# A change to a kernel

A Trainium2 kernel in raw Bass. Each change is traced through the code before it is run; then its result is given, and at the end why.

## The inputs

From the reference program:

~~~python
D_MODEL = 1024
BATCH = 1
SEQ = 1024
DEPTH = 1
GRID_W = 64
N_MEM = 256
HEAD_DIM = 64
NA_HEADS = 8
NA_WIDTH = NA_HEADS * HEAD_DIM
NA_KH = 8
NA_KW = 16
RW_HEADS = 4
RW_WIDTH = RW_HEADS * HEAD_DIM
RW_LORA_W = 64
RW_LORA_A = 64
RW_LORA_G = 128
RW_PROJ = 3 * RW_WIDTH + 2 * RW_LORA_W + 2 * RW_LORA_A + RW_LORA_G
MEM_HEADS = 4
MEM_WIDTH = MEM_HEADS * HEAD_DIM
D_MIX = NA_WIDTH + RW_WIDTH + MEM_WIDTH
P_IN = 3 * NA_WIDTH + RW_PROJ + MEM_WIDTH
MOE_GROUPS = 4
MOE_EXPERTS_PER_GROUP = 4
MOE_EXPERTS = MOE_GROUPS * MOE_EXPERTS_PER_GROUP
MOE_TOP_K = 2
MOE_D_FF = 512
MOE_BLOCK = 128
RMS_EPS = 1e-6
RW_GN_EPS = 64e-5
kernel_name = 'hybrid_natten_rwkv7_hmoe_encoder'
~~~

The reference program's inputs, by name, type and shape:

~~~text
x: float32 [1, 1024, 1024]
mem: float32 [1, 256, 1024]
attn_norm_w: float32 [1, 1024]
w_in: float32 [1, 1024, 2944]
na_q_norm_w: float32 [1, 64]
na_k_norm_w: float32 [1, 64]
na_rpb: float32 [1, 8, 15, 31]
rw_mu_prev: float32 [1, 1152]
rw_mu_next: float32 [1, 1152]
rw_w0: float32 [1, 2, 256]
rw_w2: float32 [1, 2, 64, 256]
rw_a0: float32 [1, 2, 256]
rw_a2: float32 [1, 2, 64, 256]
rw_g2: float32 [1, 128, 256]
rw_k_k: float32 [1, 256]
rw_k_a: float32 [1, 256]
rw_r_k: float32 [1, 4, 64]
rw_ln_w: float32 [1, 256]
rw_ln_b: float32 [1, 256]
mem_norm_w: float32 [1, 1024]
w_mem_kv: float32 [1, 1024, 512]
mem_q_norm_w: float32 [1, 64]
mem_k_norm_w: float32 [1, 64]
w_out: float32 [1, 1024, 1024]
ffn_norm_w: float32 [1, 1024]
moe_w_group: float32 [1, 1024, 4]
moe_b_group: float32 [1, 4]
moe_w_expert: float32 [1, 1024, 16]
moe_b_expert: float32 [1, 16]
moe_w_gate: float32 [1, 16, 1024, 512]
moe_w_up: float32 [1, 16, 1024, 512]
moe_w_down: float32 [1, 16, 512, 1024]
~~~

## The kernel

This version passes the check below. Parts that the changes do not touch are left out, as marked.

~~~python
from contextlib import ExitStack
import math
import concourse.bass as bass
from concourse import mybir
F32 = mybir.dt.float32
I32 = mybir.dt.int32
ALU = mybir.AluOpType
ACT = mybir.ActivationFunctionType
AX = mybir.AxisListType
ds = bass.ds
P = 128
D = 1024
KD = D // P
SEQ = 1024
TT = SEQ // P
# ... lines 16 to 20 left out
NA_PAIRS = 4
# ... lines 22 to 25 left out
CHUNK = 64
NCH = SEQ // CHUNK
NEG = -1.0e30
NG, NE, FF = 4, 16, 512
KF = FF // P
SURE = 2 * SEQ // P
ROW = 64
NOV = 32
TURN = 6
TURNS = -(-NOV // TURN)
GU_SETS = 3
COLS = P // ROW
OVERS = (SEQ - P) // ROW
SLOTS = 1024
ENTRY = 8
HALF_READ, HALF_WRITE, WEIGHT, ROW_READ, ROW_WRITE = 0, 1, 2, 6, 7
NEXT_HALF = 3
EXPERTS = [NE // NG * g + i for i in range(NE // NG) for g in range(NG)]
# ... lines 44 to 89 left out
UNITS = [(d, p) for d in range(2) for p in range(RW_PAIRS)]
HALVES = [(h, half) for h in range(2) for half in range(2)]
SIDE = 32
def step_chunk(i, d):
    return i if d == 0 else NCH - 1 - i
def bias_background(pool, s, filled):
    neg = s.inp["neg_fill"].rearrange("c d k -> c (d k)")
# ... lines 97 to 107 left out
def bias_columns(eng, s, v, placed):
    rpb = s.inp["na_rpb"]
# ... lines 110 to 137 left out
def projection(nc, s):
    with ExitStack() as c:
        def sb(name, shape):
            return c.enter_context(nc.sbuf_tensor("pj_" + name, shape, F32))
        def sem(name):
            return c.enter_context(nc.semaphore("pj_" + name))
# ... lines 144 to 155 left out
        squared, sum_ready, std_ready, normed, own = (sem(n) for n in ("squared", "sum", "std", "normed", "own"))
# ... lines 157 to 167 left out
        block = c.enter_context(nc.Block())
# ... lines 169 to 213 left out
        def _(pool):
            pool.wait_ge(row_normed, NORM_TILES)
            assert bias_background(pool, s, bias_filled) == BIAS_FILLS
            for p in range(RW_PAIRS):
                pool.wait_ge(kk_ready, p + 1)
                for d in range(2):
                    pool.wait_ge(taken, (9 if p else 5) + d)
                    if p:
                        pool.wait_ge(round_done, 11 + d)
                        pool.wait_ge(stored[d], 16)
                    pool.tensor_tensor(unit[d][:, :, 2, :], chunks(kk(p)), chunks(a[d]), ALU.mult).then_inc(b_ready, 1)
                for d in range(2):
                    j = 2 * p + d
                    pool.wait_ge(b_ready, j + 1)
                    pool.wait_ge(exped, j + 1)
                    pool.wait_ge(bonus_ready, p + 1)
                    for f in (2, 3):
                        pool.tensor_tensor(unit[d][:, :, f, :], unit[d][:, :, f, :], chunks(cum[d]), ALU.mult).then_inc(unit_ready, 1)
                    pool.wait_ge(unit_ready, 2 * j + 2)
                    pool.wait_ge(scaled, 2 * j + 2)
                    pool.dma_start(s.p_dram[2 * d + p].rearrange("c p k -> p c k"), unit[d][:, :, :, :].rearrange("p c f t -> p c (f t)"))\
                        .then_inc(stored[d], 16)
            for d in range(2):
                pool.wait_ge(stored[d], 32)
        @block.sync
        def _(sp):
# ... lines 240 to 258 left out
            sp.dma_start(kv_w, s.inp["w_mem_kv"].rearrange("(k p) n -> p k n", p=P)).then_inc(kv_in, 16)
            for n in range(MEM_TILES + 2, NORM_TILES):
                load_rows(n)
            for t, col in enumerate(ORDER[:PLAIN_TILES]):
# ... lines 263 to 265 left out
                if t == 1:
                    sp.dma_start(w2, s.inp["rw_w2"].rearrange("d k n -> (d k) n")).then_inc(lora_in, 16)
                    sp.dma_start(a2, s.inp["rw_a2"].rearrange("d k n -> (d k) n")).then_inc(lora_in, 16)
                    sp.dma_start(g2, s.inp["rw_g2"]).then_inc(lora_in, 16)
# ... lines 270 to 299 left out
        def _(pe):
# ... lines 301 to 338 left out
            def turn_values(p, part):
                begin()
                for k in range(8):
                    tok = slice((part * 8 + k) * CHUNK, (part * 8 + k + 1) * CHUNK)
# ... lines 343 to 363 left out
            def item_sums(t):
                n, rows, _ = item(t)
# ... lines 366 to 385 left out
            for t, half in [(0, 0), (1, 0), (0, 1), (1, 1), *((t, half) for t in range(2, C_ALL) for half in range(2))]:
# ... lines 387 to 397 left out
                if t < 2:
                    pe.wait_ge(row_stored, NORM_TILES if half else HALF_READY)
                    if t == 1:
                        pe.wait_ge(values_out if half else keys_out, 2)
# ... lines 402 to 445 left out
        def _(act):
# ... lines 447 to 493 left out
            for t, col in enumerate(ORDER):
                if item(t) is not None:
                    n, rows, _ = item(t)
# ... lines 497 to 514 left out
                if item(t) is not None:
                    n, rows, _ = item(t)
# ... lines 517 to 580 left out
        def _(dve):
# ... lines 582 to 753 left out
def attention(nc, s):
    with ExitStack() as c:
        def sb(name, shape):
            return c.enter_context(nc.sbuf_tensor(f"at_{name}", shape, F32))
        def sem(name):
            return c.enter_context(nc.semaphore(f"at_{name}"))
        widest = [key_count(MID, R) for R in range(2)]
        padded = [-(-w // HALF_P) * HALF_P for w in widest]
        tables = [sb(f"table{v}", [P, NA_PAIRS, sum(key_count(v, R) for R in range(2))]) for v in range(3)]
# ... lines 763 to 780 left out
        block = c.enter_context(nc.Block())
# ... lines 782 to 799 left out
        def _(sp):
            for i in range(2):
                load_products(sp, s, i)
            sp.wait_ge(s.ring_zeroed, 1)
            for i in range(2):
                load_inverses(sp, s, i)
            n = 0
            for v in (LEFT, RIGHT, MID):
                at = 0
                for R in range(2):
                    keys = key_count(v, R)
                    src = s.bias_dram[v, R].rearrange("(j a) q n -> a q j n", a=2)
                    for h in range(2):
                        p0 = slot(R, h) * HALF_P
                        n += 1
                        sp.wait_ge(scored, n)
                        sp.dma_start(tables[v][p0:p0 + HALF_P, :, at:at + keys], src[h]).then_inc(table_in[v], 16)
                    at += keys
        @block.gpsimd
        def _(pool):
            pool.memset(s.ring[:, :, :, :], 0.0).then_inc(s.ring_zeroed, 1)
            pool.memset(nothing[:, :], 0.0).then_inc(zeroed, 1)
            for R in range(2):
                pool.memset(pr_near[R][:, :, :], 0.0).then_inc(zeroed, 1)
            pool.wait_ge(s.values_stored, 64)
            for i, t in enumerate(COLUMN_ORDER):
                for m, n in enumerate(values(i)):
                    rows = P if m < 4 else HALF_P
                    if i < V_SLOTS:
                        pool.wait_ge(summed, 1 + 4 * i + m)
                    else:
                        pool.wait_ge(summed, len(MEMORY_STEPS) + (i - V_SLOTS + 1) * NA_PAIRS + min(m, NA_PAIRS - 1))
                    pool.indirect_dma_start(out=vring[i % V_SLOTS * 5 + m][0:rows, :], out_offset=None, in_=s.v_dram,
                                            in_offset=bass.IndirectOffsetOnAxis(ap=s.key_rows[0:rows, n:n + 1], axis=0)).then_inc(s.v_in[i % V_SLOTS], 16)
        @block.tensor
        def _(pe):
# ... lines 836 to 854 left out
            def turn(k):
# ... lines 856 to 889 left out
            for x in range(N + 3):
                if x < N:
                    scores(x)
                if 2 <= x < N + 2:
                    turn(x - 2)
                if x >= 3:
                    weigh(x - 3)
        @block.vector
        def _(dve):
# ... lines 899 to 901 left out
            def bias(k):
# ... lines 903 to 906 left out
                for R in range(2):
# ... lines 908 to 911 left out
                    table = nothing[:, :] if mem else tables[kind(t)][:, j, at:at + n]
# ... lines 913 to 940 left out
        @block.scalar
        def _(act):
            for x in range(N + 2):
                if x < N:
                    for R in range(2):
                        act.wait_ge(biased, 2 * x + R + 1)
                        if x >= 3 and R == 0:
                            act.wait_ge(turned, x - 2)
                        n = keys_of(x, R)
                        act.activation(pr(x, R)[:, x % 3, 0:n], ssb[R][:, x % 2, 0:n], ACT.Exp, bias=nm[:, x % 2, R:R + 1], scale=-1.0,
                                       accum_out=rs[:, x % 3, R:R + 1]).then_inc(exped, 1)
                if x >= 2:
                    k = x - 2
                    act.wait_ge(turned, k + 1)
                    if k >= 2:
                        act.wait_ge(summed, k - 1)
                    cols = BASE[1] + -(-pieces(k, 1) // 2) * HALF_P
                    act.activation(ptb[:, k % 2, :, 0:cols], ps_t[:, :, 0:cols], ACT.Copy).then_inc(pt_ready, 1)
def load_products(sp, s, i):
    for d in range(2):
        src = bass.AP(s.p_dram.tensor, (2 * d * NCH + step_chunk(i, d)) * P * 4 * CHUNK, [[4 * CHUNK, P], [NCH * P * 4 * CHUNK, 2], [1, 4 * CHUNK]])
        sp.dma_start(s.units[i % 3][:, 2 * d:2 * d + 2, :, :].rearrange("p n f t -> p n (f t)"), src).then_inc(s.unit_in[i % 3], 16)
def load_inverses(sp, s, i):
    for q, (h, half) in enumerate(HALVES):
        for d in range(2):
            matrix = ((d * 2 + h) * NCH + step_chunk(i, d)) * 2 + half
            src = bass.AP(s.t_dram.tensor, matrix * SIDE * SIDE, [[SIDE, SIDE], [P * SIDE * SIDE, 2], [1, SIDE]])
            sp.dma_start(s.ring[q * SIDE:(q + 1) * SIDE, i % 4, 2 * d:2 * d + 2, half * SIDE:(half + 1) * SIDE], src).then_inc(s.ring_in[i % 4], 16)
HEADS = [(0, HD), (HD, P)]
def scan(nc, s):
    NU = len(UNITS)
    with ExitStack() as c:
        def sb(name, shape):
            return c.enter_context(nc.sbuf_tensor("sc_" + name, shape, F32))
        def sem(name):
            return c.enter_context(nc.semaphore("sc_" + name))
# ... lines 977 to 979 left out
        lm = room[:, 0:12 * NU * HD].rearrange("p (b n f v) -> p b n f v", b=2, n=NU, f=6)
        room = s.wd[1].rearrange("p k n -> p (k n)")
        wu, st, stp, sq = (room[:, a * HD:b * HD] for a, b in ((0, 4 * NU), (4 * NU, 5 * NU), (5 * NU, 6 * NU), (6 * NU, 6 * NU + 4 * RW_PAIRS)))
        wu = wu.rearrange("p (n f v) -> p n f v", n=NU, f=4)
        st, stp = (t.rearrange("p (n v) -> p n v", n=NU) for t in (st, stp))
        sq = s.sq = sq.rearrange("p (b a n v) -> p b a n v", b=2, a=2, n=RW_PAIRS)
        moment = s.moment
        ps = c.enter_context(nc.psum_tensor("sc_ps", [P, NU, 2, 512], F32))
        W, FIRST, LOW, U, Y, STATE = (HD * n for n in range(6))
        prods, masked, pre_scaled = (sem(n) for n in ("products", "masked", "pre_scaled"))
        w_sum, w_out, first_sum, first_out, low_sum, low_out, u_sum, u_out, y_sum, y_out, s_out = (
            sem(n) for n in ("w_sum", "w_out", "first_sum", "first_out", "low_sum", "low_out", "u_sum", "u_out", "y_sum", "y_out", "s_out"))
        y_summed, y_centred, y_squared, y_spread, y_rooted, y_inverted, y_scaled = (
            sem("y_" + n) for n in ("summed", "centred", "squared", "spread", "rooted", "inverted", "scaled"))
        def final_y(i):
            return yb[:, NCH - 1 - i:i + 1:2 * i + 1 - NCH, :, :]
        nc.all_engine_barrier()
        block = c.enter_context(nc.Block())
# ... lines 998 to 1014 stand in the diff
                load_products(sp, s, i)
# ... lines 1016 to 1025 stand in the diff
                if n == 0:
                    pe.wait_ge(s.unit_in[i % 3], 32 * (i // 3 + 1))
                f = s.units[i % 3]
                if i:
                    pe.wait_ge(masked, (i - 1) * NU + n + 1)
# ... lines 1031 to 1038 left out
            for n in range(NU):
                products(0, n)
            for i in range(NCH):
                f, t_inv, b = s.units[i % 3], s.ring[:, i % 4], i % 2
                for n, (d, p) in enumerate(UNITS):
                    at, ch = i * NU + n, step_chunk(i, d)
                    pe.wait_ge(masked, at + 1)
                    pe.wait_ge(s_out, at + 1)
                    if i:
                        pe.wait_ge(y_out, at - NU + 1)
# ... lines 1049 to 1053 left out
                if i + 1 < NCH:
                    products(i + 1, 0)
                pe.wait_ge(s.ring_in[i % 4], 128 * (i // 4 + 1))
                for n in range(NU):
                    at = i * NU + n
                    pe.wait_ge(w_out, at + 1)
# ... lines 1060 to 1062 left out
                if i + 1 < NCH:
                    products(i + 1, 1)
                for n in range(NU):
                    at = i * NU + n
# ... lines 1067 to 1069 left out
                    mm.then_inc(low_sum, 1)
                if i + 1 < NCH:
                    products(i + 1, 2)
                for n in range(NU):
                    at = i * NU + n
# ... lines 1075 to 1078 left out
                if i + 1 < NCH:
                    products(i + 1, 3)
                for n, (d, p) in enumerate(UNITS):
                    at, ch = i * NU + n, step_chunk(i, d)
# ... lines 1083 to 1089 left out
                    mm.then_inc(y_sum, 1)
        @block.vector
        def _(dve):
            def mask(i, n):
                at = i * NU + n
                dve.wait_ge(prods, at + 1)
                if i >= 2:
                    dve.wait_ge(y_sum, at - 2 * NU + 1)
                dve.tensor_tensor(lm[:, i % 2, n, :, :].rearrange("p f c -> p (f c)"), ps[:, n, 0, 0:6 * HD], s.l_mask[UNITS[n][0]], ALU.mult).then_inc(masked, 1)
            def centre(i):
                at = i - FINAL + 1
                dve.wait_ge(y_out, NU * (i + 1))
# ... lines 1102 to 1105 left out
                for side, ch in enumerate((NCH - 1 - i, i)):
# ... lines 1107 to 1123 left out
            def statistics(i):
                if i - 3 >= FINAL:
                    scale(i - 3)
                if FINAL <= i - 2 < NCH:
                    spread(i - 2)
                if FINAL <= i - 1 < NCH:
                    centre(i - 1)
            dve.memset(st[:, :, :], 0.0).then_inc(s_out, NU)
            for n in range(NU):
                mask(0, n)
            for i in range(NCH):
                statistics(i)
                if i + 1 < NCH:
                    mask(i + 1, 0)
                    mask(i + 1, 1)
                for n in range(NU):
                    at = i * NU + n
                    dve.wait_ge(low_sum, at + 1)
                    dve.tensor_tensor(wu[:, n, 2, :], ps[:, n, 1, LOW:LOW + HD], wu[:, n, 0, :], ALU.add).then_inc(low_out, 1)
                if i + 1 < NCH:
                    mask(i + 1, 2)
                    mask(i + 1, 3)
                for n, (d, p) in enumerate(UNITS):
                    at, ch = i * NU + n, step_chunk(i, d)
                    dve.wait_ge(y_sum, at + 1)
# ... lines 1149 to 1151 left out
                    if i < NCH // 2:
# ... lines 1153 to 1155 left out
        @block.scalar
        def _(act):
            def square(i):
                at = i - FINAL + 1
                act.wait_ge(y_centred, 2 * at)
                if at > 2:
                    act.wait_ge(y_spread, at - 2)
                act.activation(sq[:, i % 2], final_y(i), ACT.Square).then_inc(y_squared, 1)
            def root(i):
                at = i - FINAL + 1
                act.wait_ge(y_spread, at)
                if at > 3:
                    act.wait_ge(y_inverted, at - 3)
                act.activation(moment[:, i % 3, ROOT], moment[:, i % 3, VAR], ACT.Sqrt, bias=s.gn_eps, scale=1.0 / HD).then_inc(y_rooted, 1)
            def statistics(i):
                if FINAL <= i - 2 < NCH:
                    root(i - 2)
                if FINAL <= i - 1 < NCH:
                    square(i - 1)
            for i in range(NCH):
                for n, (d, p) in enumerate(UNITS):
                    act.wait_ge(s_out, i * NU + n + 1)
                    act.activation(stp[:, n, :], st[:, n, :], ACT.Copy, scale=s.ec[:, n, step_chunk(i, d):step_chunk(i, d) + 1]).then_inc(pre_scaled, 1)
                    act.wait_ge(w_sum, i * NU + n + 1)
                    act.activation(wu[:, n, 0, :], ps[:, n, 1, W:W + HD], ACT.Copy).then_inc(w_out, 1)
                for n in range(NU):
                    act.wait_ge(first_sum, i * NU + n + 1)
                    act.activation(wu[:, n, 1, :], ps[:, n, 1, FIRST:FIRST + HD], ACT.Copy, scale=-1.0).then_inc(first_out, 1)
                for n in range(NU):
                    act.wait_ge(u_sum, i * NU + n + 1)
                    act.activation(wu[:, n, 3, :], ps[:, n, 1, U:U + HD], ACT.Copy, scale=-1.0).then_inc(u_out, 1)
                statistics(i)
MEAN, VAR, ROOT, RATE = range(4)
FINAL = NCH // 2
ATTENTION, RWKV = (0, 1, 2, 3, 6, 7), (4, 5)
EARLY = 2
def out_products(pe, s, t, half, chunks):
    for k in chunks:
        mm = pe.matmul(s.ps_out[:, t % 2, half * 512:(half + 1) * 512], s.mixT[:, k, t * P:(t + 1) * P],
                       s.w_out[:, k, half * 512:(half + 1) * 512], start=(k == ATTENTION[0]), stop=(k == RWKV[-1]))
    return mm
def rwkv_out(nc, s):
    with ExitStack() as c:
        def sem(name):
            return c.enter_context(nc.semaphore("ro_" + name))
# ... lines 1201 to 1204 left out
            sem(n) for n in ("summed", "centred", "squared", "spread", "rooted", "inverted", "scaled"))
        LAST = NCH - 1
        def final_y(i):
# ... lines 1208 to 1213 stand in the diff
                for i in range(NCH):
                    for p0, p1 in HEADS:
                        mm = pe.matmul(pair_ps[p][p0:p1, i * CHUNK:(i + 1) * CHUNK], yb[p0:p1, i, p, :], s.fold[p0:p1, :], start=True, stop=True)
                mm.then_inc(turned, 1)
            def bonus_sums(p):
                pe.wait_ge(stored, p + 1)
# ... lines 1220 to 1226 stand in the diff
                turn(p)
            out_products(pe, s, 0, 1, ATTENTION)
            bonus_sums(0)
            out_products(pe, s, 1, 0, ATTENTION)
            bonus_sums(1)
            out_products(pe, s, 1, 1, ATTENTION)
        @block.scalar
        def _(act):
            act.wait_ge(centred, 2)
            act.activation(s.sq[:, LAST % 2], final_y(LAST), ACT.Square).then_inc(squared, 1)
            for n, i in enumerate((LAST - 1, LAST)):
                act.wait_ge(spread, n + 1)
                act.activation(s.moment[:, i % 3, ROOT], s.moment[:, i % 3, VAR], ACT.Sqrt, bias=s.gn_eps, scale=1.0 / HD).then_inc(rooted, 1)
            for p in range(RW_PAIRS):
                act.wait_ge(turned, p + 1)
                act.activation(yt[:, p, :], pair_ps[p][:, :], ACT.Identity, scale=s.par("ln_w", 2)[:, p:p + 1], bias=s.par("ln_b", 2)[:, p:p + 1]).then_inc(stored, 1)
        @block.vector
        def _(dve):
            def scale(i, count):
                dve.reciprocal(s.moment[:, i % 3, RATE], s.moment[:, i % 3, ROOT]).then_inc(inverted, 1)
                dve.wait_ge(inverted, count)
                dve.tensor_tensor(final_y(i), final_y(i), s.moment[:, i % 3, RATE].unsqueeze(3).to_broadcast([P, 2, RW_PAIRS, HD]), ALU.mult).then_inc(scaled, 1)
            dve.tensor_reduce(s.moment[:, LAST % 3, MEAN], final_y(LAST), AX.X, ALU.add).then_inc(summed, 1)
            dve.wait_ge(summed, 1)
            for side, ch in enumerate((0, LAST)):
                dve.scalar_tensor_tensor(out=yb[:, ch], in0=s.moment[:, LAST % 3, MEAN, side].unsqueeze(2).to_broadcast([P, RW_PAIRS, HD]), scalar=-1.0 / HD,
                                         in1=yb[:, ch], op0=ALU.mult, op1=ALU.add).then_inc(centred, 1)
            dve.tensor_reduce(s.moment[:, (LAST - 1) % 3, VAR], s.sq[:, (LAST - 1) % 2], AX.X, ALU.add).then_inc(spread, 1)
            scale(LAST - 2, 1)
            dve.wait_ge(squared, 1)
            dve.tensor_reduce(s.moment[:, LAST % 3, VAR], s.sq[:, LAST % 2], AX.X, ALU.add).then_inc(spread, 1)
            dve.wait_ge(rooted, 1)
            scale(LAST - 1, 2)
            dve.wait_ge(rooted, 2)
            dve.wait_ge(centred, 2)
            scale(LAST, 3)
            for p in range(RW_PAIRS):
                v = s.proj[:, S_V + p, :]
                dve.wait_ge(bonus, p + 1)
                dve.tensor_tensor(v, pair_ps[p][:, :], v, ALU.mult).then_inc(with_v, 1)
                dve.wait_ge(with_v, p + 1)
                dve.wait_ge(stored, p + 1)
                dve.tensor_tensor(yt[:, p, :], yt[:, p, :], v, ALU.add).then_inc(joined, 1)
                dve.wait_ge(joined, p + 1)
                dve.tensor_tensor(s.mixT[:, 4 + p, :], yt[:, p, :], s.mixT[:, 4 + p, :], ALU.mult)
# ... lines 1272 to 1277 left out
def out_projection_router(nc, s):
    with ExitStack() as c:
        def sb(name, shape, dt=F32):
            return c.enter_context(nc.sbuf_tensor("op_" + name, shape, dt))
        def sem(name):
            return c.enter_context(nc.semaphore("op_" + name))
# ... lines 1284 to 1286 left out
        wr = s.proj[:, C_ALL - 1, 0:KD * (NG + NE)].rearrange("p (k n) -> p k n", k=KD)
        br = sb("br", [P, NG + NE])
        st = sb("st", [P, 2, 4])
        lg = sb("lg", [P, TT, NG + NE])
# ... lines 1291 to 1308 left out
        step, zeroed, cleared, tok_ready = (sem(n) for n in ("step", "zeroed", "cleared", "tok"))
        shifted, group_exp, second_peak, second_exp, stacked, ranked, placed, scattered = (
            sem(n) for n in ("shifted", "group_exp", "second_peak", "second_exp", "stacked", "ranked", "placed", "scattered"))
        block = c.enter_context(nc.Block())
        tok = s.tok_dram.rearrange("(g i r) c -> i r g c", g=NG, i=NE // NG)
        out_rows = s.out.rearrange("o (t p) n -> t p (o n)", p=P)
        iota4, iota16 = s.iota[:, 0:4], s.iota[:, 0:NE]
        @block.sync
        def _(sp):
            sp.dma_start(wf[:, :], s.inp["ffn_norm_w"].to_broadcast([P, D])).then_inc(router_in, 16)
            sp.dma_start(wr[:, :, 0:NG], s.inp["moe_w_group"].rearrange("(p k) n -> p k n", p=P)).then_inc(router_in, 16)
            sp.dma_start(wr[:, :, NG:], s.inp["moe_w_expert"].rearrange("(p k) n -> p k n", p=P)).then_inc(router_in, 16)
            sp.dma_start(br[:, 0:NG], s.inp["moe_b_group"].to_broadcast([P, NG])).then_inc(router_in, 16)
            sp.dma_start(br[:, NG:], s.inp["moe_b_expert"].to_broadcast([P, NE])).then_inc(router_in, 16)
            sp.wait_ge(zeroed, 1)
            sp.dma_start(s.tok_dram.rearrange("(p g n) c -> p g (n c)", p=P, n=16),
                         unused[:, :, :].rearrange("p n c -> p (n c)").unsqueeze(1).to_broadcast([P, NE * SLOTS // P // 16, 16 * ENTRY])).then_inc(cleared, 16)
            for load in expert_loads(s, EXPERTS[0], 0, 0):
                load(sp)
            expert_loads(s, EXPERTS[1], 1, 1)[2](sp)
            for t in range(TT):
                if t == TT - 1:
                    sp.wait_ge(done, 2 * TT)
                    for load in expert_loads(s, EXPERTS[1], 1, 1)[0:2]:
                        load(sp)
                sp.wait_ge(normed, 2 * t + 2)
                sp.dma_start(s.h_dram[t * P:(t + 1) * P, :], h[:, t % 2, :]).then_inc(rows_out[t % 2], 16)
                sp.dma_start(out_rows[t], s.x1[:, t, :]).then_inc(s.out_in, 16)
            for u in range(2):
                sp.wait_ge(rows_out[u], 16 * TT // 2)
            sp.wait_ge(scattered, 16 * 2 * TT)
            sp.dma_start(s.idx[:, 0:2, :], tok[0, 0:P, 0:2, :]).then_inc(s.idx_first, 16)
            sp.dma_start(s.idx[:, 2:NG, :], tok[0, 0:P, 2:NG, :]).then_inc(s.idx_rest, 16)
            for i in range(1, NE // NG):
                sp.dma_start(s.idx[:, i * NG:(i + 1) * NG, :], tok[i, 0:P, :, :]).then_inc(s.idx_rest, 16)
        @block.gpsimd
        def _(pool):
            pool.wait_ge(cleared, 16)
            pool.wait_ge(tok_ready, 1)
            for g in range(PAIRS):
                pool.wait_ge(placed, g + 1)
                for t in (2 * g, 2 * g + 1):
                    for k in range(2):
                        pool.indirect_dma_start(out=s.tok_dram, out_offset=bass.IndirectOffsetOnAxis(ap=slot[:, k, t:t + 1], axis=0),
                                                in_=entry[:, t, k, :], in_offset=None).then_inc(scattered, 16)
            pool.wait_ge(s.idx_first, 16)
            for e in range(2):
                expert_rows(s, pool, e)
        @block.tensor
        def _(pe):
            def ranks(g):
                pe.wait_ge(stacked, g + 1)
                flat = both[:, :, :].rearrange("p t e -> p (t e)")
                pe.matmul(pl[:, 1, 0:2 * NE], s.before, flat, start=True, stop=True)
                pe.matmul(pl[:, 1, 2 * NE:4 * NE], s.ones, flat, start=True, stop=True).then_inc(ranked, 1)
            def logits_of(q):
# ... lines 1365 to 1368 left out
                for part in range(2):
                    pe.wait_ge(copied, 2 * q + part + 1)
                    for k in HALF_K[part]:
                        mm = pe.matmul(pl[:, 0, 0:NG + NE], hT[:, q % 2, k, :], wr[:, k, :], start=(k == 0), stop=(k == KD - 1))
                mm.then_inc(logits, 1)
            def turn(q):
                if q:
                    pe.wait_ge(copied, 2 * q)
                for part in range(2):
                    pe.wait_ge(normed, 2 * q + part + 1)
                    for k in HALF_K[part]:
                        mm = pe.transpose(pt[:, k, :], h[:, q % 2, k * P:(k + 1) * P], s.ident)
# ... lines 1381 to 1386 stand in the diff
                for half in range(2):
                    products(t, half)
                if t >= 2:
                    logits_of(t - 2)
                if t:
                    turn(t - 1)
# ... lines 1393 to 1397 left out
            turn(TT - 2)
# ... lines 1399 to 1401 left out
            turn(TT - 1)
            logits_of(TT - 1)
            ranks(PAIRS - 1)
        @block.vector
        def _(dve):
# ... lines 1407 to 1421 left out
            def choose(g):
                two = slice(2 * g, 2 * g + 2)
                gl, el, oh = lg[:, two, 0:NG], lg[:, two, NG:], s.oh[:, :, two, :]
# ... lines 1425 to 1440 left out
            def weigh(g):
                two = slice(2 * g, 2 * g + 2)
# ... lines 1443 to 1451 left out
            def place(g):
                two = slice(2 * g, 2 * g + 2)
# ... lines 1454 to 1471 left out
                link(dve.tensor_scalar(entry[:, :, :, col + NEXT_HALF], token, 2.0, 1.0, ALU.mult, ALU.add))
            link(dve.tensor_copy(entry[:, :, :, ROW_READ], token))
            dve.tensor_copy(entry[:, :, :, ROW_WRITE], token).then_inc(tok_ready, 1)
# ... lines 1475 to 1481 stand in the diff
            def norm(t):
                dve.wait_ge(rooted, t + 1)
                dve.reciprocal(st[:, t % 2, 2:3], st[:, t % 2, 1:2]).then_inc(inverted, 1)
# ... lines 1485 to 1490 left out
                for part in range(2):
                    k = slice(HALF_K[part][0], HALF_K[part][-1] + 1)
                    dve.scalar_tensor_tensor(out=by_run(h[:, t % 2, :], KD)[:, k, :], in0=interleaved(s.x1[:, t, :], KD)[:, k, :], scalar=st[:, t % 2, 2:3],
                                             in1=interleaved(wf[:, :], KD)[:, k, :], op0=ALU.mult, op1=ALU.mult).then_inc(normed, 1)
            def bias(q):
                dve.wait_ge(logits, q + 1)
                dve.tensor_tensor(lg[:, q, :], pl[:, 0, 0:NG + NE], br[:, :], ALU.add).then_inc(biased, 1)
# ... lines 1498 to 1523 left out
        @block.scalar
        def _(act):
# ... lines 1526 to 1530 left out
            def square(t):
# ... lines 1532 to 1536 left out
                act.activation(sq[:, :], s.x1[:, t, :], ACT.Square, accum_out=st[:, t % 2, 0:1]).then_inc(summed, 1)
                act.wait_ge(summed, t + 1)
                act.activation(st[:, t % 2, 1:2], st[:, t % 2, 0:1], ACT.Sqrt, bias=s.eps, scale=1.0 / D).then_inc(rooted, 1)
            def copy(q):
                if q >= 2:
                    act.wait_ge(logits, q - 1)
                for part in range(2):
                    act.wait_ge(turned, 2 * q + part + 1)
                    k = slice(HALF_K[part][0], HALF_K[part][-1] + 1)
# ... lines 1546 to 1557 left out
def expert_loads(s, e, g, u):
    def load(dst, name, layout, done):
        rows = s.inp[name].rearrange(layout, p=P)
        rows = rows[e:e + 1] if isinstance(e, int) else rows[ds(e, 1)]
        return lambda eng: eng.dma_start(dst, rows.rearrange("o p k f -> p (o k) f")).then_inc(done, 16)
    return (load(s.wg[g], "moe_w_gate", "e (p k) f -> e p k f", s.wg_in[g]), load(s.wu[g], "moe_w_up", "e (p k) f -> e p k f", s.wu_in[g]),
            load(s.wd[u], "moe_w_down", "e (k p) f -> e p k f", s.wd_in[u]))
def expert_rows(s, pool, e):
    pool.indirect_dma_start(out=s.expert_x[:, e % 2, :], out_offset=None, in_=s.h_dram,
                            in_offset=bass.IndirectOffsetOnAxis(ap=s.idx[:, e, ROW_READ:ROW_READ + 1], axis=0)).then_inc(s.x_in[e % 2], 16)
def experts(nc, s):
    with ExitStack() as c:
        def sb(name, shape, dt=F32):
            return c.enter_context(nc.sbuf_tensor("ex_" + name, shape, dt))
        def sem(name):
            return c.enter_context(nc.semaphore("ex_" + name))
        idx_o = sb("idx_o", [P, TURNS * TURN + 2, ENTRY], I32)
        acc, acc_o = s.proj[:, 2:4, :], s.proj[:, C_ALL - 1, 0:512]
        weight = s.idx[:, :, WEIGHT].bitcast(F32)
# ... lines 1577 to 1589 left out
        ovn, ends = (sb(n, [P, NE]) for n in ("ovn", "ends"))
# ... lines 1591 to 1597 left out
        py = c.enter_context(nc.psum_tensor("ex_py", [P, 2, 512], F32))
# ... lines 1599 to 1603 left out
        x_turned, x_copied, gated, upped, silu, hidden, h_turned, h_copied, downed, summed = (
            sem(n) for n in ("x_turned", "x_copied", "gated", "upped", "silu", "hidden", "h_turned", "h_copied", "downed", "summed"))
        step, tables, spared, taken = (sem(n) for n in ("step", "tables", "spared", "taken"))
# ... lines 1607 to 1611 left out
        block = c.enter_context(nc.Block())
        def overflow_count(eng):
            eng.wait_ge(tables, 1)
            return eng.value_load(s.blk[0:1, 2 * NOV:2 * NOV + 1], min_val=0, max_val=NOV)
        def overflow(eng, body, n=None):
            n = overflow_count(eng) if n is None else n
            with eng.Fori(0, TURNS) as i:
                with ExitStack() as nest:
                    for u in range(TURN):
                        nest.enter_context(eng.If(i * TURN + u < n))
                        body(i * TURN + u, i * (TURN // 2) + u // 2, i * (TURN // GU_SETS) + u // GU_SETS, u)
            return n
        @block.sync
        def _(sp):
            sp.wait_ge(s.out_in, 16 * TT)
            for e in range(2, NE):
                for load, used in zip(expert_loads(s, EXPERTS[e], e % GU_SETS, e % 2)[0:2], (gated, upped)):
                    if e >= GU_SETS:
                        sp.wait_ge(used, e - GU_SETS + 1)
                    load(sp)
            def load_weights(b, i, third, turn):
                e = sp.value_load(s.blk[0:1, ds(b, 1)], min_val=0, max_val=NE - 1)
                for load, used in zip(expert_loads(s, e, (NE + turn) % GU_SETS, turn % 2)[0:2], (gated, upped)):
                    sp.wait_ge(used, b + (NE - GU_SETS + 1))
                    load(sp)
            overflow(sp, load_weights)
        @block.gpsimd
        def _(pool):
            def read_rows(e):
                if e >= NG:
                    pool.wait_ge(s.row_written[e % NG], 16 * (e // NG))
                if e >= 2:
                    pool.wait_ge(summed, e - 1)
                pool.indirect_dma_start(out=acc[:, e % 2, :], out_offset=None, in_=rows,
                                        in_offset=bass.IndirectOffsetOnAxis(ap=s.idx[:, e, ROW_WRITE:ROW_WRITE + 1], axis=0),
                                        bounds_check=SEQ - 1, oob_is_err=False).then_inc(s.row_in[e % 2], 16)
            def write_rows(e):
                pool.wait_ge(summed, e + 1)
                pool.indirect_dma_start(out=rows, out_offset=bass.IndirectOffsetOnAxis(ap=s.idx[:, e, ROW_WRITE:ROW_WRITE + 1], axis=0),
                                        in_=y[:, e % 2, :], in_offset=None, bounds_check=SEQ - 1, oob_is_err=False).then_inc(s.row_written[e % NG], 16)
# ... lines 1652 to 1654 left out
            def entries(b):
                row = pool.value_load(s.blk[0:1, NOV + b:NOV + b + 1], min_val=0, max_val=NE * SLOTS - ROW)
                pool.dma_start(idx_o[0:ROW, b, :], s.tok_dram[ds(row, ROW), :]).then_inc(idx_in, 16)
                pool.dma_start(idx_o[ROW:P, b, 0:NEXT_HALF], s.tok_dram[ds(row, ROW), NEXT_HALF:2 * NEXT_HALF]).then_inc(idx_in, 16)
            def take(b, turn, count):
                pool.tensor_copy(idx_u[:, turn:turn + 1, :], idx_o[:, ds(b, 1), :]).then_inc(taken, 1)
                pool.wait_ge(taken, count)
            def gather(turn):
                u = turn % 2
                pool.indirect_dma_start(out=xo[0:ROW, u, :], out_offset=None, in_=s.h_dram,
                                        in_offset=bass.IndirectOffsetOnAxis(ap=idx_u[0:ROW, turn, ROW_READ:ROW_READ + 1], axis=0)).then_inc(xo_in[u], 16)
            pool.sem_inc(spared, 1)
            for u in range(2):
                pool.memset(xo[:, u, :], 0.0).then_inc(zeroed, 1)
            pool.wait_ge(s.idx_rest, 16 * NE // NG)
            pool.wait_ge(s.out_in, 16 * TT)
            pool.wait_ge(x_turned, 1)
            expert_rows(s, pool, 2)
            read_rows(0)
            for e in range(NE):
                if e + 1 < NE:
                    read_rows(e + 1)
                if e + 3 < NE:
                    pool.wait_ge(x_turned, e + 2)
                    expert_rows(s, pool, e + 3)
                if e == 6:
                    pool.wait_ge(tables, 1)
# ... lines 1682 to 1684 left out
                if e == NE - 2:
                    pool.wait_ge(zeroed, 2)
                    pool.wait_ge(idx_in, 32 * NOV)
                    for b in range(2):
                        take(b, b, b + 1)
                        gather(b)
                    pool.sem_inc(xo_turned, 1)
                write_rows(e)
            for g in range(NG):
                pool.wait_ge(s.row_written[g], 16 * NE // NG)
            def rest(b, i, third, turn):
                u = turn % 2
                pool.indirect_dma_start(out=acc_o, out_offset=None, in_=halves,
                                        in_offset=bass.IndirectOffsetOnAxis(ap=idx_u[:, turn, HALF_READ:HALF_READ + 1], axis=0)).then_inc(s.half_in[u], 16)
                pool.wait_ge(xo_turned, b + 2)
                take(b + 2, (turn + 2) % TURN, b + 3)
                pause(b * 3 + 1)
                gather((turn + 2) % TURN)
                pool.wait_ge(summed_o, b + 2)
                pause(b * 3 + 2)
                pool.indirect_dma_start(out=halves, out_offset=bass.IndirectOffsetOnAxis(ap=idx_u[:, turn, HALF_WRITE:HALF_WRITE + 1], axis=0),
# ... lines 1706 to 1709 left out
        @block.tensor
        def _(pe):
# ... lines 1712 to 1725 left out
            def down(e):
# ... lines 1727 to 1730 left out
                for half in range(2):
                    for j in range(KF):
                        mm = pe.matmul(py[:, half, :], hT[:, j, :], wd[e % 2][:, j, half * 512:(half + 1) * 512],
                                       start=(j == 0), stop=(j == KF - 1))
                mm.then_inc(downed, 1)
            turn_x(0)
            for e in range(NE):
                u, g = e % 2, e % GU_SETS
                pe.wait_ge(x_copied, e + 1)
                pe.wait_ge(wg_in[g], e // GU_SETS * 16 + 16)
# ... lines 1741 to 1747 left out
                pe.wait_ge(wu_in[g], e // GU_SETS * 16 + 16)
# ... lines 1749 to 1767 left out
            def block_of_rows(b, i, third, turn):
                u, g = turn % 2, (NE + turn) % GU_SETS
                fixed = len(range(g, NE, GU_SETS))
# ... lines 1771 to 1801 left out
                mm.then_inc(downed, 1)
            overflow(pe, block_of_rows, n)
        @block.scalar
        def _(act):
            def finish(e):
                act.wait_ge(h_turned, e + 1)
# ... lines 1808 to 1813 stand in the diff
                    expert_loads(s, EXPERTS[e], e % GU_SETS, e % 2)[2](act)
                act.wait_ge(gated, e + 1)
                if e:
                    act.wait_ge(hidden, e)
                act.activation(sg[:, :], pg[:, :], ACT.Silu).then_inc(silu, 1)
# ... lines 1819 to 1834 stand in the diff
        def _(dve):
            count = 0
            def link(ins):
                nonlocal count
# ... lines 1839 to 1848 left out
            def finish(e):
                dve.wait_ge(downed, e + 1)
                dve.wait_ge(s.row_in[e % 2], 16 * (e // 2 + 1))
                if e >= 2:
                    dve.wait_ge(s.row_written[(e - 2) % NG], 16 * ((e - 2) // NG + 1))
                dve.scalar_tensor_tensor(out=y[:, e % 2, :], in0=py[:, :, :].rearrange("p a n -> p (a n)"), scalar=weight[:, e:e + 1], in1=acc[:, e % 2, :], op0=ALU.mult, op1=ALU.add).then_inc(summed, 1)
            def overflow_blocks():
# ... lines 1856 to 1859 left out
                link(dve.tensor_copy(s.blk[:, 2 * NOV:2 * NOV + 1], ends[:, NE - 1:NE]))
            def overflow_rows():
# ... lines 1862 to 1866 left out
                link(dve.tensor_copy(s.blk[:, 0:NOV], be[:, :]))
# ... lines 1868 to 1871 left out
                dve.tensor_copy(s.blk[:, NOV:2 * NOV], first[:, :]).then_inc(tables, 1)
# ... lines 1873 to 1896 left out
            def block_of_rows(b, i, third, turn):
                u = turn % 2
# ... lines 1899 to 1904 left out
                dve.wait_ge(downed, b + (NE + 1))
                dve.wait_ge(s.half_in[u], i * 16 + 16)
                dve.scalar_tensor_tensor(out=yo[:, :], in0=py[:, 0, :], scalar=weight_o[:, turn:turn + 1], in1=acc_o, op0=ALU.mult, op1=ALU.add).then_inc(summed_o, 1)
            overflow(dve, block_of_rows)
def hybrid_layer(nc, inp, consts, params, out):
# ... lines 1910 to 1912 left out
    s.inp = inp
# ... lines 1914 to 1918 left out
    s.tok_dram = dram("slot_tokens", (NE * SLOTS, ENTRY), I32)
    s.out = out
    s.p_dram = dram("products", (4, NCH, P, 4 * CHUNK))
    s.a_dram = dram("couplings", (2, P, SIDE * SIDE))
    s.t_dram = dram("inverses", (2, P, SIDE * SIDE))
    top = ExitStack()
    cst = top.enter_context(nc.sbuf_tensor("cst", [P, NCC], F32))
    par = top.enter_context(nc.sbuf_tensor("par", [P, NPC], F32))
# ... lines 1927 to 1930 left out
    s.ident, s.pair_ones, s.ones, s.before, s.fold = (const(n) for n in ("ident", "pair_ones", "ones", "before", "fold"))
# ... lines 1932 to 1934 left out
    with top:
        s.bias_filled = top.enter_context(nc.semaphore("bias_filled"))
        s.out_in = top.enter_context(nc.semaphore("out_in"))
        s.row_written, s.row_in = ([top.enter_context(nc.semaphore(f"{n}{g}")) for g in range(k)] for n, k in (("row_written", NG), ("row_in", 2)))
        s.row_written_o, s.half_in = ([top.enter_context(nc.semaphore(f"{n}{u}")) for u in range(2)] for n in ("row_written_o", "half_in"))
        s.values_stored = top.enter_context(nc.semaphore("values_stored"))
# ... lines 1941 to 1946 stand in the diff
        s.mixT = top.enter_context(nc.sbuf_tensor("mixT", [P, KD, SEQ], F32))
        s.proj = top.enter_context(nc.sbuf_tensor("proj", [P, C_ALL, SEQ], F32))
        s.units = [s.proj[:, t, :].rearrange("p (n f c) -> p n f c", n=len(UNITS), f=4) for t in (S_LW, S_LA, C_ALL - 1)]
        s.ring = s.proj[:, S_LG, :].rearrange("p (u n c) -> p u n c", u=4, n=len(UNITS))
        s.ec = top.enter_context(nc.sbuf_tensor("ec", [P, 4, NCH], F32))
# ... lines 1952 to 1959 left out
        s.x1 = s.proj[:, 2:TT + 2, :]
        s.blk = top.enter_context(nc.sbuf_tensor("blk", [P, 2 * NOV + 1], I32))
        s.oh = top.enter_context(nc.sbuf_tensor("oh", [P, 2, TT, NE], F32))
        s.chosen = top.enter_context(nc.sbuf_tensor("chosen", [P, 2, TT], F32))
        s.rank = top.enter_context(nc.sbuf_tensor("rank", [P, 2, TT], F32))
        s.count = top.enter_context(nc.sbuf_tensor("count", [P, NE], F32))
        def weights(ap):
            return ap.rearrange("p a n -> p (a n)").rearrange("p (k f) -> p k f", k=KD)
        wd = top.enter_context(nc.sbuf_tensor("wd", [P, 2, KF, D], F32))
# ... lines 1969 to 1971 left out
        s.idx = top.enter_context(nc.sbuf_tensor("idx", [P, NE, ENTRY], I32))
        s.expert_x = top.enter_context(nc.sbuf_tensor("expert_x", [P, 2, D], F32))
        s.moment = top.enter_context(nc.sbuf_tensor("moment", [P, 3, 4, 2, RW_PAIRS], F32))
        c_mix = ExitStack()
        s.w_out = c_mix.enter_context(nc.sbuf_tensor("w_out", [P, KD, D], F32))
        scan(nc, s)
        with nc.Block() as block:
            @block.gpsimd
            def _(pool):
                pool.sem_clear(range(s.unit_stored[-1].num + 1, 256))
        s.idx_first, s.idx_rest = (top.enter_context(nc.semaphore(n)) for n in ("idx_first", "idx_rest"))
        s.x_in = [top.enter_context(nc.semaphore(f"x_in{u}")) for u in range(2)]
        s.wg_in, s.wu_in, s.wd_in = ([top.enter_context(nc.semaphore(f"{name}{u}")) for u in range(k)]
                                     for name, k in (("wg_in", GU_SETS), ("wu_in", GU_SETS), ("wd_in", 2)))
# ... lines 1986 to 2005 left out
    for name, before in (("f", lambda a, b: a < b), ("b", lambda a, b: a > b)):
# ... lines 2007 to 2020 left out
_INS = ['x', 'mem', 'w_in', 'na_rpb', 'rw_w2', 'rw_a2', 'rw_g2', 'w_mem_kv', 'w_out', 'ffn_norm_w', 'moe_w_group',
# ... lines 2022 to 2050 left out
~~~

## The check

Each version is built for the chip and then run in the instruction-level simulator with its race detector on. The run must end, and the outputs must be finite and agree with the reference within bounds. A version can fail by a data race, a semaphore race, a deadlock, NaN or inf, wrong values, a read of memory that it has not written, or a refusal by the build. The simulator fills memory that was never written with NaN and refuses most reads of bytes that still belong to an earlier tile.

## Change 1, to the kernel above

~~~diff
--- before.py
+++ after.py
@@ -998,17 +998,9 @@
         @block.sync
         def _(sp):
             def load_piece(n):
-                k, half = n // 2, slice(n % 2 * 512, n % 2 * 512 + 512)
-                if k < KD:
+                if n < 2 * len(ATTENTION):
+                    k, half = ATTENTION[n // 2], slice(n % 2 * 512, n % 2 * 512 + 512)
                     sp.dma_start(s.w_out[:, k, half], s.inp["w_out"][k * P:(k + 1) * P, half]).then_inc(s.w_out_in, 16)
-                else:
-                    t = k - KD
-                    sp.dma_start(s.x1[:, t, half], s.inp["x"][t * P:(t + 1) * P, half]).then_inc(s.x1_in[t // 2], 16)
-            def load_pieces(i):
-                load_piece(2 * (i - 2))
-                if i >= 3:
-                    sp.wait_ge(low_sum, NU * (i - 1))
-                load_piece(2 * (i - 2) + 1)
             for i in range(2, NCH):
                 if i >= 3:
                     sp.wait_ge(y_sum, NU * (i - 2))
@@ -1016,10 +1008,7 @@
                 if i >= 4:
                     sp.wait_ge(u_sum, NU * (i - 3))
                 load_inverses(sp, s, i)
-                load_pieces(i)
-            for i in range(NCH, NCH + 2):
-                sp.wait_ge(y_sum, NU * (i - 2))
-                load_pieces(i)
+                load_piece(i - 2)
         @block.tensor
         def _(pe):
             def products(i, n):
@@ -1208,6 +1197,12 @@
             return yb[:, NCH - 1 - i:i + 1:2 * i + 1 - NCH, :, :]
         block = c.enter_context(nc.Block())
         yb = s.proj[:, 0:2, :].rearrange("p n t -> p (n t)").rearrange("p (c n v) -> p c n v", n=RW_PAIRS, v=HD)
+        @block.sync
+        def _(sp):
+            for k in RWKV:
+                sp.dma_start(s.w_out[:, k, :], s.inp["w_out"][k * P:(k + 1) * P, :]).then_inc(s.w_late_in, 16)
+            for t in range(TT):
+                sp.dma_start(s.x1[:, t, :], s.inp["x"][t * P:(t + 1) * P, :]).then_inc(s.x1_in[t // 2], 16)
         @block.tensor
         def _(pe):
             def turn(p):
@@ -1220,7 +1215,7 @@
                 for half in range(2):
                     mm = pe.matmul(pair_ps[p][:, half * 512:(half + 1) * 512], s.pair_ones, s.proj[:, S_BONUS[p], half * 512:(half + 1) * 512], start=True, stop=True)
                 mm.then_inc(bonus, 1)
-            pe.wait_ge(s.w_out_in, 16 * 2 * KD)
+            pe.wait_ge(s.w_out_in, 16 * 2 * len(ATTENTION))
             out_products(pe, s, 0, 0, ATTENTION)
             pe.wait_ge(scaled, 3)
             for p in range(RW_PAIRS):
@@ -1381,6 +1376,7 @@
                     mm.then_inc(turned, 1)
             def products(t, half):
                 out_products(pe, s, t, half, RWKV if t < EARLY else ATTENTION + RWKV).then_inc(done, 1)
+            pe.wait_ge(s.w_late_in, 16 * len(RWKV))
             for t in range(TT - 1):
                 if t >= 2:
                     pe.wait_ge(added, 2 * (t - 1))
@@ -1475,7 +1471,7 @@
             link(dve.memset(s.count[:, :], 0.0))
             def add(t, half):
                 if half == 0 and t % 2 == 0:
-                    dve.wait_ge(s.x1_in[t // 2], 64)
+                    dve.wait_ge(s.x1_in[t // 2], 32)
                 dve.wait_ge(done, 2 * t + half + 1)
                 x = s.x1[:, t, half * 512:(half + 1) * 512]
                 dve.tensor_tensor(x, s.ps_out[:, t % 2, half * 512:(half + 1) * 512], x, ALU.add).then_inc(added, 1)
@@ -1808,6 +1804,9 @@
                 if e:
                     act.wait_ge(downed, e)
                 act.activation(hT[:, :, :].rearrange("p a b -> p (a b)"), ph[:, :], ACT.Copy).then_inc(h_copied, 1)
+            def load_down(b, turn):
+                e = act.value_load(s.blk[0:1, ds(b, 1)], min_val=0, max_val=NE - 1)
+                expert_loads(s, e, (NE + turn) % GU_SETS, turn % 2)[2](act)
             for e in range(NE):
                 if e >= 2:
                     act.wait_ge(downed, e - 1)
@@ -1819,16 +1818,17 @@
                 if e:
                     finish(e - 1)
             finish(NE - 1)
+            act.wait_ge(tables, 1)
+            load_down(0, 0)
             act.sem_inc(silu_o, 1)
             act.sem_inc(ho_copied, 1)
             def block_of_rows(b, i, third, turn):
-                e = act.value_load(s.blk[0:1, ds(b, 1)], min_val=0, max_val=NE - 1)
-                expert_loads(s, e, (NE + turn) % GU_SETS, turn % 2)[2](act)
+                act.wait_ge(downed, b + NE)
+                load_down(b + 1, turn + 1)
                 act.wait_ge(gated, b + (NE + 1))
                 act.wait_ge(hidden_o, b + 1)
                 act.activation(sgo[:, :], pg[:, 0:256], ACT.Silu).then_inc(silu_o, 1)
                 act.wait_ge(ho_turned, b + 1)
-                act.wait_ge(downed, b + NE)
                 act.activation(hoT[:, :], ph[:, 0:256], ACT.Copy).then_inc(ho_copied, 1)
             overflow(act, block_of_rows)
         @block.vector
@@ -1941,6 +1941,7 @@
         s.ring_zeroed = top.enter_context(nc.semaphore("ring_zeroed"))
         s.unit_in, s.ring_in = ([top.enter_context(nc.semaphore(f"{name}{u}")) for u in range(k)] for name, k in (("unit_in", 3), ("ring_in", 4)))
         s.x1_in = [top.enter_context(nc.semaphore(f"x1_in{n}")) for n in range(TT // 2)]
+        s.w_late_in = top.enter_context(nc.semaphore("w_late_in"))
         s.w_out_in = top.enter_context(nc.semaphore("w_out_in"))
         s.v_in = [top.enter_context(nc.semaphore(f"v_in{u}")) for u in range(V_SLOTS)]
         s.unit_stored = [top.enter_context(nc.semaphore(f"unit_stored{d}")) for d in range(2)]
~~~

### Trace

1. Hunks in order.
 - Scan sync: `load_piece` keeps only `w_out` rows of `ATTENTION`, one half per trip. The `x1` branch, `load_pieces`, the `low_sum` wait and trips 16 and 17 go.
 - `rwkv_out`: a new sync stream loads `s.w_out[:, 4:6]` on `w_late_in` and eight `x1` tiles on `x1_in[t // 2]`.
 - `rwkv_out` tensor: the `w_out_in` target becomes 16 * 2 * 6.
 - Router tensor: a wait on `w_late_in` for 32.
 - Router vector: `x1_in` target 64 becomes 32.
 - Experts scalar: `load_down` is named; block 0 is loaded before the loop, and block b+1 inside trip b, with the `downed` wait moved to the front.
 - A top-level semaphore `w_late_in`.

2. Scan pieces. `load_piece(i - 2)` runs for i = 2..15, so n = 0..13. n = 0 gives k = 0, half 0:512; n = 7 gives `ATTENTION[3]` = 3, half 512:1024; n = 11 gives `ATTENTION[5]` = 7, half 512:1024. n = 12 and 13 load nothing. Twelve DMAs of 16 give 192, and `pe.wait_ge(s.w_out_in, 16 * 2 * len(ATTENTION))` asks 192. The full total is needed, so no subset can pass it.

3. Do the removed waits carry another load? `load_products(i)` rewrites `units[i % 3]`, last used by step i-3, behind `sp.wait_ge(y_sum, NU * (i - 2))`. For i = 3 that is 4, all units of step 0; for i = 15 it is 52, steps 0..12. `load_inverses(i)` rewrites `ring[i % 4]` behind `u_sum` at NU * (i - 3): 4 for i = 4, step 0; 48 for i = 15, steps 0..11, and slot 15 % 4 = 3 was last used by step 11. Neither needs `low_sum`. That wait paced only the second piece.

4. The late `w_out` rows. Their first readers are the `RWKV` chunks 4 and 5. In `rwkv_out` every printed `out_products` call passes `ATTENTION`, so none touches them. In the router `products` uses `RWKV` for t = 0, 1 and all chunks afterwards. `pe.wait_ge(s.w_late_in, 16 * len(RWKV))` stands before that loop: two DMAs, 32 wanted. The accumulation is unchanged: start at chunk 0, stop at 5, the same order per bank.

5. The `x1` rows. `s.x1 = s.proj[:, 2:TT + 2, :]`, tiles 2..9. For t = 0, 1 the semaphore is `x1_in[0]`, and for t = 6, 7 `x1_in[3]`: two DMAs each, 32. The vector engine waits 32 at t = 0, 2, 4, 6, half 0, ahead of the first `add` of each pair. Destination [128, 1024], source 128 rows of `x`; shapes match.

6. Does `rwkv_out` use tiles 2..9 while they fill? It reads `proj[:, 0:2]` as `yb`, `S_V + p` and `S_BONUS[p]`. The values of the latter two names are left out. The earlier kernel filled the same tiles from scan trip 10 (n = 16) to trip 17 (n = 31), before any `rwkv_out` read, and a value held there would have been overwritten before it was used. So the live values of `rwkv_out` lie elsewhere. The same holds for anything `rwkv_out` would write there, since the router reads those tiles as `x`.

7. Does the scan still use tiles 2..9 when the new sync stream starts? It would matter if `units` or `ring` lie there. Between the two stands a separate `nc.Block()` whose pool runs `sem_clear` over the scan's own semaphores. That clear is usable only if leaving the scan's block orders all its engines first, and entering the next one follows the clear. The same boundary therefore orders the new loads after the scan's readers.

8. Can that clear hit `w_late_in`? The range begins at `s.unit_stored[-1].num + 1`. The new semaphore is entered before `w_out_in`, `v_in` and `unit_stored`, in the persistent stack, so its number falls below the range, like `x1_in`. Its increments come after the clear in any case.

9. Experts, block 0. `load_down(0, 0)` writes `wd[0]`; its last reader is expert 14. `finish(NE - 1)` waits `downed` at 15, which is experts 0..14 complete. `tables` reaches 1 on the copy that ends the table writes, and `act.wait_ge(tables, 1)` precedes the read of `blk[0, 0]`. Expert 15 uses `wd[1]`, so the two do not meet.

10. Experts, loop. Trip b = 0 waits `downed` >= 16, expert 15 done, then loads block 1 into `wd[1]`. Trip b = 1 waits 17, block 0 done, and loads `wd[0]`. Trip b = 5, turn 5: 21 covers blocks 0..4; `turn + 1` = 6 gives `wd[0]`, whose last reader is block 4. Trip b = 6, turn 0, writes `wd[1]`, last read by block 5, with 22 waited. Parity survives the turn boundary because `TURN` is even.

11. Counts on `wd_in`: fixed experts give each slot 8 loads, 128; block b is the (b // 2 + 1)-th after that, in the same order as before. Could two loads on one slot be in flight? Block b+1 is loaded after block b-1 is down, and that block consumed its own load. The tensor engine's exact wait is left out, but the sequence on each slot is unaltered.

12. Does the earlier `downed` wait close a cycle? Trip b waits for block b-1's `down`, which needs `ho_copied` from trip b-1, already issued by this engine. For b = 0 it needs `h_copied` 16, produced by `finish(NE - 1)`. Block b's `down` is not asked for before its copy. The later copy into `hoT` still follows the same wait, so `hoT` is not rewritten under the reader.

13. The prefetch past the end. Trip b = n - 1 reads `blk[0, n]`, and with n = 0 the first load reads `blk[0, 0]`; no earlier consumer read an expert number at or beyond n. `max_val=NE - 1` and the DRAM row need at most 15. `s.blk[:, 0:NOV]` is written whole from `be`, so the word is written for n <= 31; for n = 32 the word would be `first[0]`, a row number. How `be` is formed for an idle block (possibly 16) is in left-out lines. One printed hint: `entries` value-loads a row with max `NE * SLOTS - ROW`, and the wait `32 * NOV` means it runs for all 32 blocks, so the row table is bounded for idle blocks; `be` itself is not shown bounded. This remains the open risk.

14. The surplus load itself. Its destination `wd[n % 2]` was last read by block n-2, complete under the wait, and no block reads it afterwards. Its increment is beyond every wait that is met. It moves finite weights if the expert number is legal. What follows the experts block is left out.

15. Weighing. The moved `w_out` and `x1` loads agree in counts, readers and order; the block prefetch agrees in slots and semaphores. The riskiest new access is `blk[0, n]` with its weight row; on printed lines only the full-width copy `s.blk[:, 0:NOV]` covers it, and its upper bound is unseen. If it failed, it would be as an out-of-bounds access. No printed line shows a failure, so the forecast is a pass with that reservation.

Verdict before the run: it passes the check (chance of passing: 66 in 100).

### Result

The version failed with a semaphore race.

~~~text
SemaphoreRace: The program ends on core 0 but no engine of the core is ordered after these semaphore increments. Wait for each on core 0 before the program ends (a plain Pool drain also waits for Pool's own DMAs):
  semaphore $237 wd_in1: Activation (I-12777) (incremented it to 176)
~~~

## Trying a fix

The message names an Activation increment that brings `wd_in1` to 176, with nothing ordered after it before the program ends. Eight fixed loads per slot give 128, and 176 is three more: blocks 1, 3 and 5 on slot 1. Trip b now calls `load_down(b + 1, turn + 1)` without asking whether block b+1 exists, so trip 4 loads block 5. The tensor engine's wait stands in left-out lines; likely it runs only for real blocks, so five blocks ran and block 5's load has no consumer. `load_down(0, 0)` has the same slip when the count is 0. A repair must skip the surplus load or wait for it. The guard `b + 1 < n` also keeps the last trip from reading `blk[0, 32]`, a row number; block 0 gets a wait instead.

~~~diff
--- before.py
+++ after.py
@@ -1819,5 +1819,5 @@
                     finish(e - 1)
             finish(NE - 1)
-            act.wait_ge(tables, 1)
+            n = overflow_count(act)
             load_down(0, 0)
             act.sem_inc(silu_o, 1)
@@ -1825,5 +1825,6 @@
             def block_of_rows(b, i, third, turn):
                 act.wait_ge(downed, b + NE)
-                load_down(b + 1, turn + 1)
+                with act.If(b + 1 < n):
+                    load_down(b + 1, turn + 1)
                 act.wait_ge(gated, b + (NE + 1))
                 act.wait_ge(hidden_o, b + 1)
@@ -1831,5 +1832,6 @@
                 act.wait_ge(ho_turned, b + 1)
                 act.activation(hoT[:, :], ph[:, 0:256], ACT.Copy).then_inc(ho_copied, 1)
-            overflow(act, block_of_rows)
+            overflow(act, block_of_rows, n)
+            act.wait_ge(s.wd_in[0], 16 * (NE // 2 + 1))
         @block.vector
         def _(dve):
~~~

With n blocks the guarded trips load blocks 1 to n-1, each with a consumer, so `wd_in1` ends at 160 for n = 5. The last wait asks 144 of slot 0, which block 0's load always supplies; later increments there follow `downed`, hence the consumer of block 0's load. New risks are an `If` closed in mid-body, the count register kept through the loop, and a fault hidden behind the first message. The forms match printed ones, so a pass is likely. Chance of passing: 85 in 100.

The patched version passed the check.

On the checked input, the run leaves no increment unordered and shows no further fault behind the first message; the patched version was not run on a chip. The patch cures the fault and keeps the prefetch, giving up only the surplus load at the last trip. The printed `overflow(pe, block_of_rows, n)` runs the tensor engine's block body only for real blocks. That its wait on `wd_in` stands inside that body, and that the run had five blocks, are inferences from the message and the pass. Guard and last wait were not tested apart, but the last wait is on slot 0 and cannot order the increment of `wd_in1` that the message names; only the guard removes it. With no overflow block, block 0's load is still issued for an unused `blk[0, 0]`; an `If` could skip it.

## Why change 1 failed

The deciding rule comes from the message: some engine must be ordered after each DMA increment before the program ends, whether or not the data is read. Before the change, `nest.enter_context(eng.If(i * TURN + u < n))` admitted a block's load and its consumer together.

Whether a chip is harmed is unclear. The surplus data goes to a slot that no later block reads, but the DMA may still be in flight at the end, and the Trainium skill's DMA page asks that a semaphore be 0 at its first DMA use.

The trace in hindsight. Step 14 reached the surplus load and let it go: "Its increment is beyond every wait that is met." It asked only whether a reader of `wd` could be hurt, and did not test the increment against the end of the program. Step 13 had already named trip n - 1 and the n = 0 case, so the printed lines gave n + 1 loads against n trips. Step 11 counted slots only up to the consumed blocks, so its "the sequence on each slot is unaltered" is false: one slot gets an extra load at the end. Step 15 repeated this with "the block prefetch agrees in slots and semaphores".

Step 15 then ranked the bound of `blk[0, n]` as the open risk. The run reported no fault there. The patched version no longer reads that word in the loop, though it still reads `blk[0, 0]` before it.

To carry over. When a load is moved one trip ahead in a loop with a runtime count, compare loads issued with waits met at the last trip and at zero trips; under this checker, a DMA increment that no engine is ordered after before the program ends fails, even if its data is never read.
